# A change to a kernel

A Trainium2 kernel in Tile for eight cores. Each change is traced through the code before it is run; then its result is given, and at the end why.

## The inputs

From the reference program:

~~~python
D_MODEL = 1024
BATCH = 1
SEQ = 512
DEPTH = 1
NSA_HEADS = 8
NSA_KV_GROUPS = 2
NSA_HEAD_DIM = 64
NSA_WIDTH = NSA_HEADS * NSA_HEAD_DIM
NSA_KV_WIDTH = NSA_KV_GROUPS * NSA_HEAD_DIM
CMP_LEN = 32
CMP_STRIDE = 16
CMP_HIDDEN = 256
SEL_BLOCK = 64
SEL_TOPN = 16
WINDOW = 512
Q_BLOCK = 128
ROPE_THETA = 500000.0
ROPE_DIM = NSA_HEAD_DIM // 4
RET_HEADS = 4
RET_QK_DIM = 128
RET_V_DIM = 256
RET_QK_WIDTH = RET_HEADS * RET_QK_DIM
RET_V_WIDTH = RET_HEADS * RET_V_DIM
RET_CHUNK = 128
RET_ROPE_BASE = 10000.0
RMS_EPS = 1e-6
GN_EPS = 1e-6
PROJ_SIZES = (
    NSA_WIDTH,
    NSA_KV_WIDTH,
    NSA_KV_WIDTH,
    NSA_KV_WIDTH,
    NSA_KV_WIDTH,
    NSA_KV_WIDTH,
    NSA_KV_WIDTH,
    NSA_HEADS * 3,
    NSA_WIDTH,
    RET_QK_WIDTH,
    RET_QK_WIDTH,
    RET_V_WIDTH,
    RET_V_WIDTH,
    D_MODEL,
    D_MODEL,
)
PROJ_TOTAL = sum(PROJ_SIZES)
kernel_name = "hybrid_nsa_retention_gated_block"
_drawn_inputs = setup_float32
def setup_float32(seed: int = 0) -> dict:
    key = jax.random.key(0)
    ks = jax.random.split(key, 16)
    f32 = jnp.float32
    nrm = lambda k, shape, fan_in: jax.random.normal(k, shape, f32) * (fan_in ** -0.5)
    cmp_in = CMP_LEN * NSA_HEAD_DIM
    return {
        "x": jax.random.normal(ks[0], (BATCH, SEQ, D_MODEL), f32),
        "norm_pre": 1.0 + 0.05 * jax.random.normal(ks[1], (D_MODEL,), f32),
        "w_in": nrm(ks[2], (D_MODEL, PROJ_TOTAL), D_MODEL),
        "b_nsa_gate": 0.1 * jax.random.normal(ks[3], (NSA_HEADS * 3,), f32),
        "cmp_pe_k": 0.02 * jax.random.normal(ks[4], (CMP_LEN, NSA_HEAD_DIM), f32),
        "cmp_w1_k": nrm(ks[5], (cmp_in, CMP_HIDDEN), cmp_in),
        "cmp_w2_k": nrm(ks[6], (CMP_HIDDEN, NSA_HEAD_DIM), CMP_HIDDEN),
        "cmp_pe_v": 0.02 * jax.random.normal(ks[7], (CMP_LEN, NSA_HEAD_DIM), f32),
        "cmp_w1_v": nrm(ks[8], (cmp_in, CMP_HIDDEN), cmp_in),
        "cmp_w2_v": nrm(ks[9], (CMP_HIDDEN, NSA_HEAD_DIM), CMP_HIDDEN),
        "w_nsa_o": nrm(ks[10], (NSA_WIDTH, D_MODEL), NSA_WIDTH),
        "w_ret_o": nrm(ks[11], (RET_V_WIDTH, D_MODEL), RET_V_WIDTH),
        "w_out": nrm(ks[12], (D_MODEL, D_MODEL), D_MODEL),
        "norm_post": 1.0 + 0.05 * jax.random.normal(ks[13], (D_MODEL,), f32),
    }
def setup_float32(seed=0):
    import zlib
    import numpy as np
    out = dict(_drawn_inputs(seed))
    spreads = {}
    factors = {'b_nsa_gate': 8.0, 'cmp_pe_k': 64.0, 'cmp_pe_v': 8.0}
    for name, (base, spread) in spreads.items():
        noise = np.random.default_rng([zlib.crc32(name.encode()), seed]).standard_normal(out[name].shape)
        drawn = base * np.exp(spread * noise) if base else spread * noise
        out[name] = __import__('jax').numpy.asarray(drawn.astype(out[name].dtype))
    for name, factor in factors.items():
        out[name] = (out[name] * factor).astype(out[name].dtype)
    return out
def setup_inputs():
    return {k: jnp.asarray(v).astype(jnp.bfloat16) for k, v in setup_float32(0).items()}
~~~

## The kernel

This version passes the check below.

~~~python
import math
import numpy as np
import ml_dtypes
from concourse import mybir
import concourse.bass as bass
from concourse.libnrt import PhysicalAddress, get_dma_mask_from_physical, logical_to_physical_core_id
BF = mybir.dt.bfloat16
F32 = mybir.dt.float32
ALU = mybir.AluOpType
AF = mybir.ActivationFunctionType
AX = mybir.AxisListType
NEG = -1.0e30
ORDER = """
poa0 g1_00 g1_03 g1_02 g1_01 wm g1_11 g1_10 qc1 g1_13 qc0 g1_12 qc3 pr2_0 pr2_1 ro0 qc2 pr2_2 pr2_3 pr2_4 pr2_5 pr2_6 ro1 pr2_7 pr3_0 pr3_1 pr3_2
pr3_3 pr3_4 kvb pr3_5 pr3_6 pr3_7 pr0_0 pr0_1 pe1 pr0_2 pr0_3 pr0_4 pr0_5 pr0_6 pr0_7 u1 pr1_0 pr1_1 pr1_2 pr1_3 pr1_4 pr1_5 pr1_6 pr1_7 pv0_0 pv0_1
pv0_2 pe0 tqr3 pps pv0_3 pv0_4 pv0_5 peT pv0_6 pv0_7 pv1_0 u0 pv1_1 pv1_2 pv1_3 pv1_4 pv1_5 pv1_6 pv1_7 pv2_0 pv2_1 pv2_2 pv2_3 pv2_4 rq pv2_5 tqr2
tqr1 tqr0 pv2_6 pv2_7 pv3_0 CC qkT pv3_1 pv3_2 tqn KK VV tcn qkx qT tk pb0_0 pb0_1 pb0_2 pb0_3 cT pb0_4 pb0_5 pb0_6 pb0_7 pb1_0 pb1_1 pb1_2 pb1_3
pb1_4 pb1_5 pb1_6 pb1_7 pb2_0 KT pb2_1 pb2_2 pb2_3 pb2_4 pb2_5 kc0 kc1 pb2_6 pb2_7 pb3_0 pb3_1 pb3_2 pb3_3 pb3_4 pb3_5 pb3_6 pb3_7 pv3_3 pv3_4 pv3_5
th pv3_6 gl pv3_7 aSp0 gs1 vr zs rS0 gs2 mx0 rS1 rS2 mx1 ex0 wm ph rd1 ex1 rl0 rd2 dg0 rl1 rd0 aT0 dg1 aSp1 cp0 ge1 pz_0 pz_1 aT1 mx2 PV0 ge2 rpv cp1
ge3 mx3 hib ex2 pz_2 bst pz_3 ex3 pz_4 pz_5 rl2 pz_6 mv dg2 pz_7 rl3 hg aSp2 esb dg3 tz aT2 mx4 pk cp2 pm0_0 mx5 pm0_1 ex4 kcT vc aT3 zsT ex5 Sc PV2
pm0_2 rl4 cp3 mc pm0_3 dg4 rl5 rn aSp3 dg5 PV3 pm0_4 mx6 aT4 rw nmr mx7 pm0_5 ex6 Sx pm0_6 cp4 ex7 pm0_7 rl6 Pc pm1_0 pc dg6 mt0 PV4 aT5 pm1_1 rl7 cp5
pm1_2 dg7 pm1_3 mw0 Lc emb0 PV5 on3 aT6 pm1_4 on0 rc pm1_5 pm1_6 on1 on2 pm1_7 Pn wn tob cp6 mt1 wn tpc obT PV6 aT7 PV1 PcT mw1 cp7 obb emb1 wn PV7 wn
wn wn poc gpb oa eg0 wn wn toa gpo yb2 oaT1 oaT0 yb3 oab eg1 yb0 mb1 yb1 eop mb0 wm wm ya0 ya1 ma0 mT0 ma1 mTx mT1 wm wm wm wm wm wm wm wm wm pf0 pf1
""".split()
def input_shard_spec():
    return {"x": (None, ("core_a", "core_b", "hbm"), None)}
def _consts():
    p = np.arange(128)
    ident = np.eye(128)
    cm = np.where(p[None, :] <= p[:, None], 0.0, NEG)
    c = np.arange(32)
    cmpm = np.zeros((128, 4, 32))
    valid = np.zeros((128, 4))
    for b in range(4):
        t = b * 128 + p
        cmpm[:, b, :] = np.where((c[None, :] * 16 + 31 <= t[:, None]) & (c[None, :] < 31), 0.0, NEG)
        valid[:, b] = (t >= 31)
    cA = np.concatenate([ident, cm, cmpm.reshape(128, 128), valid], axis=1).astype(ml_dtypes.bfloat16)
    pos = np.arange(512, dtype=np.float64)
    rinv = 1.0 / (10000.0 ** np.linspace(0.0, 1.0, 64))
    ra = pos[:, None] * rinv[None, :]
    cosr = np.cos(ra).reshape(4, 128, 64).transpose(1, 0, 2)
    sinr = np.sin(ra).reshape(4, 128, 64).transpose(1, 0, 2)
    ropeR = np.concatenate([cosr, -sinr, sinr], axis=2).astype(ml_dtypes.bfloat16)
    ninv = 1.0 / (500000.0 ** (np.arange(0, 16, 2) / 16.0))
    na = pos[:, None] * ninv[None, :]
    cosn = np.cos(na).reshape(4, 128, 8).transpose(1, 0, 2)
    sinn = np.sin(na).reshape(4, 128, 8).transpose(1, 0, 2)
    cc = np.concatenate([cosn, cosn], axis=2)
    ss = np.concatenate([-sinn, sinn], axis=2)
    ropeN = np.zeros((8, 128, 4, 2, 4, 16))
    for v in range(8):
        for s in range(4):
            col = 96 * v + 32 * s
            if s == 3 or (col % 64 == 0 and (col // 64) % 4 < 2):
                ropeN[v, :, :, 0, s, :] = cc
                ropeN[v, :, :, 1, s, :] = ss
            else:
                ropeN[v, :, :, 0, s, :] = 1.0
    logg = np.log(1.0 - 2.0 ** (-5.0 - np.arange(4)))
    f = np.arange(512)
    dec = np.zeros((4, 128, 512))
    d = f[None, :] - p[:, None]
    for h in range(4):
        dec[h] = np.where(d >= 0, np.exp(np.maximum(d, 0) * logg[h]), 0.0) * (128.0 ** -0.5)
    return (cA, ropeR.reshape(128, 4 * 192), ropeN.astype(ml_dtypes.bfloat16).reshape(8, 128, 512),
            dec.astype(ml_dtypes.bfloat16))
def kernel(tc, ins, outs):
    nc = tc.nc
    cA_d, rR_d, rN_d, dec_d = _consts()
    cA_t = nc.inline_tensor(cA_d, name="cA_tab")
    rR_t = nc.inline_tensor(rR_d, name="rR_tab")
    rN_t = nc.inline_tensor(rN_d, name="rN_tab")
    dec_t = nc.inline_tensor(dec_d, name="dec_tab")
    sp = nc.sync
    pid = sp.partition_id()
    pidv = nc.vector.partition_id()
    x, w = ins["x"], ins["w_in"]
    wt = w.rearrange("(k p) c -> p k c", p=128)
    SYNC = mybir.DependencyInfo(mybir.DependencyClass.Sync, mybir.DependencyReason.DATA)
    def after(late, early):
        tc.add_manual_dep(late.ins, early.ins.name, SYNC, reason="order loads and sends")
    with tc.sbuf_pool(name="sb", bufs=1) as sb, \
         tc.psum_pool(name="psm", bufs=1) as psm:
        def bank(name, tag, dt=F32, shape=None):
            return psm.tile(shape or [128, 512 if dt is F32 else 1024], dt, name=name, tag=tag)
        ET = mybir.EngineType
        man = tc.manual_schedule(engines={ET.PE, ET.Activation, ET.DVE, ET.Pool, ET.SP})
        man.__enter__()
        gp8 = sb.tile([8, 128], BF, name="gp8")
        cA = sb.tile([128, 388], BF, name="cA")
        ident, cmask, valid = cA[:, 0:128], cA[:, 128:256], cA[:, 384:388]
        xs = sb.tile([64, 1024], BF, name="xs")
        sp.dma_start(out=xs[:], in_=x[0, :, :])
        nc.scalar.dma_start(out=cA[:], in_=cA_t[:, :])
        wA = sb.tile([128, 8, 288], BF, name="wA")
        wV = sb.tile([128, 8, 128], BF, name="wV")
        wG = sb.tile([128, 8, 67], BF, name="wG")
        wZ = sb.tile([128, 8, 128], BF, name="wZ")
        wM = sb.tile([128, 8, 256], BF, name="wM")
        g = pid // 4
        h = pid // 2
        i4 = pid % 4
        def wl(dst, off, n):
            return sp.dma_start(out=dst, in_=wt[:, :, bass.ds(off, n)])
        rN = sb.tile([128, 4, 2, 4, 16], BF, name="rN")
        wl(wA[:, :, 0:96], 512 + pid * 96, 96)
        wl(wA[:, :, 96:160], pid * 64, 64)
        wl(wA[:, :, 160:288], 1816 + (pid % 2) * 512 + h * 128, 128)
        rR = sb.tile([128, 4, 192], BF, name="rR")
        bg = sb.tile([128, 3], BF, name="bg")
        pe8 = sb.tile([32, 128], BF, name="pe8")
        eos = [sb.tile([128, 4, 512], BF, name=f"eo{q}") for q in range(2)]
        fin = (6, 9)
        mh = sb.tile([128, 4], F32, name="mh")
        nc.vector.memset(mh[:], -0.5)
        wz = sb.tile([128, 512], BF, name="wz")
        nc.vector.memset(wz[:], 0.0)
        for q in range(2):
            for _ in range(1):
                (nc.vector, nc.gpsimd)[q].memset(eos[q][:].rearrange("p r c -> p (r c)").bitcast(F32), 0.0)
        ones = sb.tile([1, 64], BF, name="ones")
        nc.vector.memset(ones[:], 1.0)
        pj = sb.tile([128, 1], BF, name="pj")
        nc.vector.tensor_copy(pj[:], wz[:, bass.ds(pidv // 4, 1)])
        nc.vector.tensor_copy(pj[:], wz[:, bass.ds(pidv // 2, 1)])
        nc.vector.tensor_copy(pj[:], wz[:, bass.ds(pidv % 2, 1)])
        nc.gpsimd.dma_start(out=gp8[:], in_=ins["norm_pre"].rearrange("(k p) -> k p", p=128))
        wj = sb.tile([128, 4], F32, name="wj")
        nc.scalar.activation(wj[:], mh[:], AF.Tanh)
        wps = bank("wps", "o")
        def warm(n):
            for _ in range(n):
                nc.tensor.matmul(wps[:], wz[:, 0:128], wz[:], start=True, stop=True)
        hTs = [sb.tile([128, 4, 8, 64], BF, name=f"hT{q}") for q in range(2)]
        ekv = sb.tile([128, 4, 8, 96], BF, name="ekv")
        ehid = sb.tile([128, 8, 32], BF, name="ehid")
        est = sb.tile([128, 8, 8], F32, name="est")
        em = [sb.tile([128, 8, 128], BF, name=f"em{a}") for a in range(2)]
        eob = sb.tile([128, 8, 128], BF, name="eob")
        eoa = sb.tile([128, 8, 128], BF, name="eoa")
        mTr = sb.tile([128, 4, 64], BF, name="mTr")
        eqk = sb.tile([128, 2, 512], BF, name="eqk")
        def hb(b, k):
            return hTs[k // 4][:, k % 4, 2 * b:2 * b + 2, :].rearrange("p r t -> p (r t)")
        def hall(k):
            return hTs[k // 4][:, k % 4].rearrange("p r t -> p (r t)")
        with tc.collective(replica_groups=[list(range(8))],
                           shared_outs=[hTs[0][:], hTs[1][:], ekv[:], ehid[:], est[:], em[0][:], em[1][:], eob[:], eoa[:], eqk[:], mTr[:]] + [eos[q][:] for q in range(2)], sems=15) as cc:
            def bcast(dst, src, i, **kw):
                n = cc.remote_dma_broadcast_einops(dst, src, remote_sem=cc.sems[i], **kw)
                trig = cc.last_trigger
                cc.wait_inc(cc.sems[i], n, acquire=[dst])
                return trig
            warm(7)
            ssq = sb.tile([64, 2], F32, name="ssq")
            junk = sb.tile([64, 1024], BF, name="junk")
            nc.scalar.activation(junk[:, 0:512], xs[:, 0:512], AF.Square, accum_out=ssq[:, 0:1])
            nc.vector.tensor_tensor_reduce(junk[:, 512:1024], xs[:, 512:1024], xs[:, 512:1024], 1.0, 1024e-6, ALU.mult, ALU.add, ssq[:, 1:2])
            ms = sb.tile([64, 1], F32, name="ms")
            nc.vector.tensor_scalar(ms[:], ssq[:, 0:1], ssq[:, 1:2], 1.0 / 1024, ALU.add, ALU.mult)
            r = sb.tile([64, 1], F32, name="r")
            nc.gpsimd.tensor_tensor(r[:], ms[:], mh[0:64, 0:1], ALU.pow)
            gps = bank("gps", "tp0", BF)
            nc.tensor.transpose(gps[:, 0:8], gp8[:], ident[0:8, 0:8])
            warm(2)
            gp = sb.tile([128, 8], F32, name="gp")
            nc.vector.tensor_copy(gp[:], gps[:, 0:8])
            xn = sb.tile([64, 1024], BF, name="xn")
            nc.vector.tensor_scalar(xn[:, 0:512], xs[:, 0:512], r[:], None, ALU.mult)
            nc.scalar.activation(xn[:, 512:1024], xs[:, 512:1024], AF.Copy, scale=r[:])
            hm = sb.tile([128, 8, 64], BF, name="hm")
            pairm = sb.tile([128, 128], F32, name="pairm")
            xo = sb.tile([128, 512], BF, name="xo")
            trig_h = []
            for q in range(2):
                tx = bank("tx", f"tp{1 - q}", BF, [128, 4, 64])
                for k in range(4):
                    nc.tensor.transpose(tx[:, k, :], xn[:, (4 * q + k) * 128:(4 * q + k + 1) * 128], ident[0:64, 0:64])
                nc.vector.tensor_tensor(hm[:, 4 * q:4 * q + 4, :], tx[:], gp[:, 4 * q:4 * q + 4].unsqueeze(2).to_broadcast([128, 4, 64]), ALU.mult)
                trig_h.append(bcast(hTs[q][:], hm[:, 4 * q:4 * q + 4, :], 7 + q, repeat="R p k t -> S p k R t"))
            for q in range(2):
                nc.vector.tensor_tensor(pairm[:, 64 * q:64 * q + 64], ident[:, 0:64], ident[:, 64:128], ALU.add)
                nc.scalar.copy(xo[64 * q:64 * q + 64, :], xs[:, 512 * q:512 * q + 512])
            warm(12)
            l2 = []
            l2.append(sp.dma_start(out=rN[:].rearrange("p b a s c -> p (b a s c)"), in_=rN_t[bass.ds(pid, 1), :, :].rearrange("o p c -> p (o c)")))
            l2.append(sp.dma_start(out=rR[:], in_=rR_t[:, :].rearrange("p (b c) -> p b c", b=4)))
            l2.append(wl(wV[:], 2840 + pid * 128, 128))
            dec = sb.tile([128, 512], BF, name="dec")
            l2.append(sp.dma_start(out=dec[:], in_=dec_t[bass.ds(h, 1), :, :].rearrange("o p c -> p (o c)")))
            l2.append(sp.dma_start(out=bg[:], in_=ins["b_nsa_gate"][bass.ds(pid * 3, 3)].partition_broadcast(128)))
            for q, s in enumerate("kv"):
                l2.append(sp.dma_start(out=pe8[:, 64 * q:64 * q + 64], in_=ins["cmp_pe_" + s][:, :]))
            gprow = sb.tile([1, 1024], BF, name="gprow")
            l2.append(sp.dma_start(out=gprow[:], in_=ins["norm_post"].rearrange("(o c) -> o c", o=1)))
            w1 = sb.tile([128, 32, 64], BF, name="w1")
            def w1l(q, nm_):
                return sp.dma_start(out=w1[64 * q:64 * q + 64, :, :],
                                    in_=ins[nm_].rearrange("(l d) c -> d l c", d=64)[:, :, bass.ds(i4 * 64, 64)])
            after(l2[0], trig_h[0])
            SB = {}
            def buf(name, shape, dt=BF):
                if name not in SB:
                    SB[name] = sb.tile(shape, dt, name=name)
                return SB[name]
            PB = {}
            def pb_(name, tag, dt=F32, shape=None):
                if name not in PB:
                    PB[name] = bank(name, tag, dt, shape)
                return PB[name]
            steps = {}
            def step(name):
                def reg(fn):
                    steps[name] = fn
                    return fn
                return reg
            def multi(names):
                def reg(fn):
                    for nm_, args in names:
                        steps[nm_] = (lambda args=args: fn(*args))
                    return fn
                return reg
            B4 = range(4)
            marks = {}
            l3 = []
            def ld(cost, d):
                l3.append((d, cost))
            w2 = sb.tile([128, 4, 64], BF, name="w2")
            ld(0.73, wl(wG[:, :, 0:64], 1304 + pid * 64, 64))
            ld(0.45, wl(wG[:, :, 64:67], 1280 + pid * 3, 3))
            for q, nm_ in enumerate(("cmp_w1_k", "cmp_w1_v")):
                ld(1.46, w1l(q, nm_))
            for q, s in enumerate("kv"):
                ld(0.18, sp.dma_start(out=w2[64 * q:64 * q + 64, :, :], in_=ins["cmp_w2_" + s].rearrange("(j p) d -> p j d", p=64)))
            ld(1.46, wl(wZ[:], 3864 + pid * 128, 128))
            ld(1.6, wl(wM[:], 4888 + pid * 256, 256))
            wro = sb.tile([128, 8, 512], BF, name="wro")
            wno = sb.tile([128, 4, 512], BF, name="wno")
            wou = sb.tile([128, 8, 1024], BF, name="wou")
            gpo = sb.tile([128, 512], BF, name="gpo")
            hc = pid % 2
            hn = (pid + 1) % 2
            for dst, nm_ in ((wro, "w_ret_o"), (wno, "w_nsa_o")):
                v_ = ins[nm_].rearrange("(r p) c -> p r c", p=128)
                for q in range(0, dst.shape[1], 2):
                    ld(0.79, sp.dma_start(out=dst[:, q:q + 2, :], in_=v_[:, q:q + 2, bass.ds(hc * 512, 512)]))
            v_ = ins["w_out"].rearrange("(r p) c -> p r c", p=128)
            for q in range(8):
                ld(0.79, sp.dma_start(out=wou[:, q:q + 1, :], in_=v_[:, bass.ds((hc if q < 4 else hn) * 4 + q % 4, 1), :]))
            kq = sb.tile([128, 4, 96], BF, name="kq")
            qkr = sb.tile([128, 4, 128], BF, name="qkr")
            prb = sb.tile([128, 4, 192], BF, name="prb")
            @multi([(f"g1_{hk}{b}", (hk, b)) for hk in range(2) for b in B4])
            def _(hk, b):
                pa = pb_(f"pa{b}", ("s0", "s1", "r", "tp0")[b])
                for k in range(4 * hk, 4 * hk + 4):
                    nc.tensor.matmul(pa[:, 0:96], hb(b, k), wA[:, k, 0:96], start=(k == 0), stop=(k == 7))
            @multi([(f"qc{b}", (b,)) for b in B4])
            def _(b):
                nc.scalar.copy(kq[:, b, :], PB[f"pa{b}"][:, 0:96])
            def rope(n4, bs, ss, nm_):
                sh = [128, n4.shape[1], n4.shape[2], 16]
                t1, t2 = buf("t1" + nm_, sh), buf("t2" + nm_, sh)
                last = nc.vector.tensor_tensor(t1[:], n4[:, :, :, 0:16], rN[:, bs, 0, ss], ALU.mult)
                nc.vector.tensor_tensor(t2[:, :, :, 0:8], n4[:, :, :, 8:16], rN[:, bs, 1, ss, 0:8], ALU.mult)
                nc.vector.tensor_tensor(t2[:, :, :, 8:16], n4[:, :, :, 0:8], rN[:, bs, 1, ss, 8:16], ALU.mult)
                nc.vector.tensor_tensor(n4[:, :, :, 0:16], t1[:], t2[:], ALU.add)
                return last
            @multi([(f"ro{p}", (p,)) for p in range(2)])
            def _(p):
                bs = slice(2 * p, 2 * p + 2)
                marks["ro"] = rope(kq[:, bs, :].rearrange("p b (s c) -> p b s c", s=3), bs, slice(0, 3), str(p))
            @step("rq")
            def _():
                rope(prb[:, :, 0:64].rearrange("p b (s c) -> p b s c", s=1), slice(0, 4), slice(3, 4), "q")
            @step("kvb")
            def _():
                bcast(ekv[:], kq[:], 0, repeat="R p b c -> S p b R c")
            qT = sb.tile([128, 512], BF, name="qT")
            cT = sb.tile([128, 512], BF, name="cT")
            @step("tqn")
            def _():
                t = pb_("tqn", "s0", BF)
                for b in B4:
                    for d in range(2):
                        nc.tensor.transpose(t[64 * d:64 * d + 64, b * 128:(b + 1) * 128], prb[:, b, 0:64], ident)
            @step("qT")
            def _():
                nc.scalar.activation(qT[:], PB["tqn"][:, 0:512], AF.Copy, scale=0.125)
            @step("tcn")
            def _():
                t = pb_("tcn", "tp1", BF)
                for b in B4:
                    nc.tensor.transpose(t[:, b * 128:(b + 1) * 128], CC[:, b].rearrange("p r c -> p (r c)"), ident)
            @step("cT")
            def _():
                nc.scalar.copy(cT[:], PB["tcn"][:, 0:512])
            peT = sb.tile([128, 32], BF, name="peT")
            @step("pps")
            def _():
                nc.tensor.transpose(pb_("pps", "tp1", BF)[:, 0:32], pe8[:], ident[0:32, 0:32])
            @step("gpb")
            def _():
                t = pb_("gpb", "tp1")
                for q in range(2):
                    nc.tensor.matmul(t[64 * q:64 * q + 64, :], ones[:], gprow[:, 512 * q:512 * q + 512], start=True, stop=True, skip_group_check=True)
            @step("gpo")
            def _():
                nc.scalar.copy(gpo[:], PB["gpb"][:])
            @step("peT")
            def _():
                nc.scalar.copy(peT[:], PB["pps"][:, 0:32])
            kcb = [sb.tile([128, 16, 31], BF, name=f"kcb{hf}") for hf in range(2)]
            @multi([(f"kc{hf}", (hf,)) for hf in range(2)])
            def _(hf):
                src = cT[:, hf * 16:hf * 16 + 496].rearrange("p (c l) -> p l c", l=16)
                (nc.vector if hf == 0 else nc.gpsimd).tensor_tensor(
                    kcb[hf][:], src, peT[:, hf * 16:hf * 16 + 16].unsqueeze(2).to_broadcast([128, 16, 31]), ALU.add)
            KK = sb.tile([128, 4, 2, 64], BF, name="KK")
            VV = sb.tile([128, 2, 4, 64], BF, name="VV")
            KT = sb.tile([128, 512], BF, name="KT")
            CC = sb.tile([128, 4, 2, 64], BF, name="CC")
            g4 = (pidv // 4) * 4
            kvv = ekv[:].rearrange("p b r c -> p b (r c)").rearrange("p b (w t g c) -> p b w t g c", w=3, t=2, g=2)
            gv = bass.ds(pidv // 4, 1)
            @step("KK")
            def _():
                nc.vector.tensor_copy(KK[:], kvv[:, :, 1:3, 0, gv, :].rearrange("p b w o c -> p b w (o c)"))
            @step("VV")
            def _():
                nc.vector.tensor_copy(VV[:].rearrange("p r b c -> p b r c"), kvv[:, :, 1:3, 1, gv, :].rearrange("p b w o c -> p b w (o c)"))
            @step("CC")
            def _():
                nc.vector.tensor_copy(CC[:], kvv[:, :, 0, :, gv, :].rearrange("p b t o c -> p b t (o c)"))
            @step("tk")
            def _():
                t = pb_("tk", "tp0", BF)
                for b in B4:
                    nc.tensor.transpose(t[:, b * 128:(b + 1) * 128], KK[:, b].rearrange("p r c -> p (r c)"), ident)
            @step("KT")
            def _():
                nc.scalar.copy(KT[:], PB["tk"][:, 0:512])
            zs = sb.tile([128, 4, 64], BF, name="zs")
            vr = sb.tile([128, 4, 128], BF, name="vr")
            gl = sb.tile([128, 4, 3], F32, name="gl")
            gsg = sb.tile([128, 4, 3], F32, name="gsg")
            zsT = sb.tile([128, 512], BF, name="zsT")
            ms_ = sb.tile([128, 2, 576], BF, name="ms_")
            def proj(name, tag, n, lhs, rhs):
                @multi([(f"{name}_{k}", (k,)) for k in range(8)])
                def _(k):
                    nc.tensor.matmul(pb_(name, tag)[:, 0:n], lhs(k), rhs(k), start=(k == 0), stop=(k == 7))
            def projb(name, n, tags, w):
                per = 4 // len(tags)
                for b in B4:
                    @multi([(f"{name}{b}_{k}", (k,)) for k in range(8)])
                    def _(k, b=b):
                        t = pb_(f"{name}{b // per}", tags[b // per], F32, [128, per, n])
                        nc.tensor.matmul(t[:, b % per, :], hb(b, k), w(k), start=(k == 0), stop=(k == 7), skip_group_check=True)
            projb("pr", 192, ("pj0", "pj1"), lambda k: wA[:, k, 96:288])
            projb("pv", 128, ("pj1",), lambda k: wV[:, k, :])
            projb("pb", 67, ("pj0",), lambda k: wG[:, k, :])
            proj("pz", "pj1", 512, lambda k: wZ[:, k, :], hall)
            for a in range(2):
                proj(f"pm{a}", f"pj{a}", 512, lambda k, a=a: wM[:, k, a * 128:(a + 1) * 128], hall)
            @multi([(f"pe{p}", (p,)) for p in range(2)])
            def _(p):
                nc.scalar.copy(prb[:, 2 * p:2 * p + 2, :], PB[f"pr{p}"][:])
            @multi([(f"u{p}", (p,)) for p in range(2)])
            def _(p):
                bs = slice(2 * p, 2 * p + 2)
                u, v = buf(f"u{p}", [128, 2, 2, 64]), buf(f"v{p}", [128, 2, 2, 64])
                s4 = prb[:, bs, 64:192].rearrange("p b (s c) -> p b s c", s=2)
                nc.vector.tensor_tensor(u[:], s4, rR[:, bs, 0:64].unsqueeze(2).to_broadcast([128, 2, 2, 64]), ALU.mult)
                for q in range(2):
                    nc.vector.tensor_tensor(v[:, :, q, :], s4[:, :, 1 - q, :], rR[:, bs, 64 + 64 * q:128 + 64 * q], ALU.mult)
                nc.vector.tensor_tensor(qkr[:, bs, :].rearrange("p b (s c) -> p b s c", s=2), u[:], v[:], ALU.add)
            @step("th")
            def _():
                nc.scalar.activation(buf("th", [128, 4, 64], F32)[:], PB["pb0"][:, :, 0:64], AF.Tanh, scale=0.5)
            @step("zs")
            def _():
                nc.vector.scalar_tensor_tensor(zs[:], SB["th"][:], 1.0, PB["pb0"][:, :, 0:64], ALU.add, ALU.mult)
            @step("vr")
            def _():
                nc.scalar.copy(vr[:], PB["pv0"][:])
            @step("gl")
            def _():
                nc.vector.tensor_tensor(gl[:], PB["pb0"][:, :, 64:67], bg[:].unsqueeze(1).to_broadcast([128, 4, 3]), ALU.add)
            @step("gs1")
            def _():
                nc.scalar.activation(gsg[:], gl[:], AF.Tanh, scale=0.5)
            @step("gs2")
            def _():
                nc.vector.tensor_scalar(gsg[:], gsg[:], 0.5, 0.5, ALU.mult, ALU.add)
            @step("tz")
            def _():
                nc.scalar.activation(buf("tzb", [128, 512], F32)[:], PB["pz"][:], AF.Tanh, scale=0.5)
            @step("zsT")
            def _():
                nc.vector.scalar_tensor_tensor(zsT[:], SB["tzb"][:], 1.0, PB["pz"][:], ALU.add, ALU.mult)
            @multi([(f"mt{a}", (a,)) for a in range(2)])
            def _(a):
                nc.scalar.activation(ms_[:, a, 0:512], PB[f"pm{a}"][:], AF.Tanh, scale=0.5)
            @multi([(f"mw{a}", (a,)) for a in range(2)])
            def _(a):
                nc.vector.tensor_copy(ms_[:, a, 512:576], ms_[:, a, 0:64])
            def win(t):
                ap = t
                d = ap.ap
                return bass.AP(ap.tensor, ap.offset, [list(v) for v in d[:-1]] + [[64, 8], [1, 128]])
            emC = sb.tile([128, 2, 2, 2, 128], BF, name="emC")
            @multi([(f"emb{a}", (a,)) for a in range(2)])
            def _(a):
                bcast(em[a][:], win(ms_[:, a]), (3, 14)[a], rearrange="R p S t -> S p R t")
            @multi([(f"eg{a}", (a,)) for a in range(2)])
            def _(a):
                nc.vector.tensor_copy(emC[:, :, :, a, :], em[a][:].rearrange("p (x h r) t -> p x h r t", x=2, h=2)[:, :, bass.ds(pidv % 2, 1)].rearrange("p x o r t -> p x (o r) t"))
            L = sb.tile([128, 4, 2], F32, name="L")
            nmx = sb.tile([128, 8], F32, name="nmx")
            U = [(qb, r_) for qb in (3, 2, 1, 0) for r_ in range(2)]
            U8 = [(i,) + u for i, u in enumerate(U)]
            def each(p):
                return multi([(f"{p}{u[0]}", u) for u in U8])
            @multi([(f"aSp{j}", (j,)) for j in B4])
            def _(j):
                pr = U8[2 * j:2 * j + 2]
                for i, qb, r_ in pr:
                    n = (qb + 1) * 128
                    s_ = slice(64 * r_, 64 * r_ + 64)
                    nc.tensor.matmul(pb_(f"S{i}", f"s{i % 2}")[:, 0:n], qT[s_, qb * 128:n], KT[s_, 0:n], start=True, stop=False, skip_group_check=True)
                for i, qb, r_ in pr:
                    nc.tensor.matmul(PB[f"S{i}"][:, qb * 128:(qb + 1) * 128], ident, cmask, start=False, stop=True, skip_group_check=True)
            @each("mx")
            def _(i, qb, r_):
                nc.vector.tensor_reduce(nmx[:, i:i + 1], PB[f"S{i}"][:, 0:(qb + 1) * 128], AX.X, ALU.max, negate=True)
            @each("ex")
            def _(i, qb, r_):
                n = (qb + 1) * 128
                nc.scalar.activation(buf(f"P{i}", [128, n])[:], PB[f"S{i}"][:, 0:n], AF.Exp, bias=nmx[:, i:i + 1], accum_out=L[:, qb, r_:r_ + 1])
            rl = sb.tile([128, 8], F32, name="rl")
            @each("rl")
            def _(i, qb, r_):
                nc.vector.reciprocal(rl[:, i:i + 1], L[:, qb, r_:r_ + 1])
            @each("dg")
            def _(i, qb, r_):
                nc.gpsimd.tensor_scalar(buf(f"D{i}", [128, 128])[:], ident, gsg[:, qb, 1 + r_:2 + r_], rl[:, i:i + 1], ALU.mult, ALU.mult)
            @each("aT")
            def _(i, qb, r_):
                t = pb_(f"T{i}", "tp0")
                for kb in range(qb + 1):
                    nc.tensor.matmul(t[:, kb * 128:(kb + 1) * 128], SB[f"P{i}"][:, kb * 128:(kb + 1) * 128], SB[f"D{i}"][:], start=True, stop=True, skip_group_check=True)
            @each("cp")
            def _(i, qb, r_):
                n = (qb + 1) * 128
                if i >= 4:
                    nc.vector.tensor_copy(buf(f"PT{i}", [128, n])[:], PB[f"T{i}"][:, 0:n])
                else:
                    nc.scalar.copy(buf(f"PT{i}", [128, n])[:], PB[f"T{i}"][:, 0:n])
            @step("poa0")
            def _():
                poa = pb_("poa", "o", F32, [128, 8, 64])
                nc.tensor.matmul(poa[:, 0:4].rearrange("p b c -> p (b c)"), wz[:, 0:128], wz[:, 0:256], start=True, stop=False, skip_group_check=True)
            @each("PV")
            def _(i, qb, r_):
                for kb in range(qb + 1):
                    nc.tensor.matmul(PB["poa"][:, qb, :], SB[f"PT{i}"][:, kb * 128:(kb + 1) * 128], VV[:, r_, kb, :], start=False, stop=(kb == qb), skip_group_check=True)
            qkT = sb.tile([128, 512], BF, name="qkT")
            qrT, krT = eqk[:, 0, :], eqk[:, 1, :]
            @multi([(f"tqr{b}", (b,)) for b in B4])
            def _(b):
                nc.tensor.transpose(pb_("tq", "r", BF)[:, b * 128:(b + 1) * 128], qkr[:, b, :], ident)
            @step("qkT")
            def _():
                marks["qkT"] = nc.scalar.copy(qkT[:], PB["tq"][:, 0:512])
            @step("qkx")
            def _():
                for arm in tc.SwitchCoreId([ET.Pool], n=256):
                    rank = arm.logical % 8
                    inc = 0
                    for other in (rank, rank ^ 1):
                        dphys = logical_to_physical_core_id(arm.logical - rank + other, arm.node_id_4 & 1, trn_type="TRN2")
                        pa_ = PhysicalAddress.from_phys(dphys)
                        cc.remote_dma(eqk[:, rank % 2, :], qkT[:], remote_sem=cc.sems[10], pid=pa_.pnc, routing_id=pa_.rid,
                                      dma_engine_mask=get_dma_mask_from_physical(arm.pa.phys, dphys))
                        inc += bin(get_dma_mask_from_physical(dphys, arm.pa.phys)).count("1")
                    cc.wait_inc(cc.sems[10], inc, acquire=[eqk[:]])
            groups = ((0,), (1,), (2, 3))
            def spots(gi):
                o = 0
                for jb in groups[gi]:
                    n = (4 - jb) * 128
                    yield jb, o, n
                    o += n
            @multi([(f"rS{gi}", (gi,)) for gi in range(3)])
            def _(gi):
                t = pb_(f"rs{gi}", ("r", "pj0", "pj1")[gi])
                for jb, o, n in spots(gi):
                    nc.tensor.matmul(t[:, o:o + n], krT[:, jb * 128:(jb + 1) * 128], qrT[:, jb * 128:512], start=True, stop=True, skip_group_check=True)
            @multi([(f"rd{gi}", (gi,)) for gi in range(3)])
            def _(gi):
                for jb, o, n in spots(gi):
                    nc.vector.tensor_tensor(buf(f"prt{jb}", [128, n])[:], PB[f"rs{gi}"][:, o:o + n], dec[:, 0:n], ALU.mult)
            bst = sb.tile([128, 4, 6], F32, name="bst")
            mv = sb.tile([128, 4, 2], F32, name="mv")
            @step("rpv")
            def _():
                po = pb_("po", "r", F32, [128, 4, 128])
                for ib in B4:
                    for jb in range(ib + 1):
                        nc.tensor.matmul(po[:, ib, :], SB[f"prt{jb}"][:, (ib - jb) * 128:(ib - jb + 1) * 128], vr[:, jb, :],
                                         start=(jb == 0), stop=(jb == ib), skip_group_check=True)
            @step("bst")
            def _():
                for ib in B4:
                    nc.vector.bn_stats(bst[:, ib, :], PB["po"][:, ib, :])
            @step("mv")
            def _():
                for ib in B4:
                    nc.vector.bn_aggr(mv[:, ib, :], bst[:, ib, :])
            @step("esb")
            def _():
                bcast(est[:], mv[:].rearrange("p b c -> p (b c)"), 2, repeat="R p c -> S p R c")
            s2 = sb.tile([128, 4, 2], F32, name="s2")
            dm = sb.tile([128, 4], F32, name="dm")
            va = sb.tile([128, 4], F32, name="va")
            rs = sb.tile([128, 4], F32, name="rs")
            nmr = sb.tile([128, 4], F32, name="nmr")
            on = [sb.tile([128, 128], BF, name=f"on{b}") for b in B4]
            obT = sb.tile([128, 576], BF, name="obT")
            @step("rn")
            def _():
                pv_ = est[:].rearrange("p (r q) (b c) -> p r q b c", q=2, c=2)[:, bass.ds(pidv // 2, 1)].rearrange("p o q b c -> p (o q) b c")
                nc.vector.tensor_tensor(s2[:], pv_[:, 0], pv_[:, 1], ALU.add)
                nc.vector.tensor_tensor(dm[:], pv_[:, 0, :, 0], pv_[:, 1, :, 0], ALU.subtract)
                nc.vector.scalar_tensor_tensor(dm[:], dm[:], 0.25, dm[:], ALU.mult, ALU.mult)
                nc.vector.tensor_scalar(va[:], s2[:, :, 1], 0.5, 1e-6, ALU.mult, ALU.add)
                nc.vector.tensor_tensor(va[:], va[:], dm[:], ALU.add)
            @step("rw")
            def _():
                nc.gpsimd.tensor_tensor(rs[:], va[:], mh[:], ALU.pow)
            @step("nmr")
            def _():
                nc.vector.tensor_scalar(nmr[:], s2[:, :, 0], -0.5, None, ALU.mult)
            pc = sb.tile([128, 4, 128], BF, name="pc")
            @step("pc")
            def _():
                nc.vector.tensor_tensor(pc[:], PB["po"][:], nmr[:].unsqueeze(2).to_broadcast([128, 4, 128]), ALU.add)
            @multi([(f"on{b}", (b,)) for b in B4])
            def _(b):
                nc.vector.tensor_scalar(on[b][:], pc[:, b, :], rs[:, b:b + 1], None, ALU.mult)
            @step("tob")
            def _():
                t = pb_("tob", "r", BF)
                for b in B4:
                    nc.tensor.transpose(t[:, b * 128:(b + 1) * 128], on[b][:], ident)
            @step("obT")
            def _():
                nc.vector.tensor_tensor(obT[:, 0:512], PB["tob"][:, 0:512], zsT[:], ALU.mult)
                marks["obT"] = nc.vector.tensor_copy(obT[:, 512:576], obT[:, 0:64])
            @step("obb")
            def _():
                bcast(eob[:], win(obT[:]), 4, rearrange="R p S t -> S p R t")
            hx = sb.tile([128, 31], F32, name="hx")
            h2 = sb.tile([128, 31], F32, name="h2")
            ht = sb.tile([128, 31], F32, name="ht")
            hid = sb.tile([128, 32], BF, name="hid")
            @step("ph")
            def _():
                ph = pb_("ph", "tp1")
                for l in range(32):
                    for q in range(2):
                        s_ = slice(64 * q, 64 * q + 64)
                        nc.tensor.matmul(ph[s_, 0:31], w1[s_, l, :], kcb[l // 16][s_, l % 16, :], start=(l == 0), stop=(l == 31), skip_group_check=True)
            @step("ge1")
            def _():
                c0 = math.sqrt(2.0 / math.pi)
                marks["ge"] = nc.vector.tensor_copy(hx[:], PB["ph"][:, 0:31])
                nc.vector.tensor_tensor(h2[:], hx[:], hx[:], ALU.mult)
                nc.vector.tensor_scalar(h2[:], h2[:], 0.044715 * c0, c0, ALU.mult, ALU.add)
                nc.vector.tensor_tensor(h2[:], h2[:], hx[:], ALU.mult)
                nc.vector.tensor_scalar(hx[:], hx[:], 0.5, None, ALU.mult)
                nc.vector.memset(hid[:, 31:32], 0.0)
            @step("ge2")
            def _():
                nc.scalar.activation(ht[:], h2[:], AF.Tanh)
            @step("ge3")
            def _():
                nc.vector.scalar_tensor_tensor(hid[:, 0:31], ht[:], 1.0, hx[:], ALU.add, ALU.mult)
            @step("hib")
            def _():
                bcast(ehid[:], hid[:], 1, repeat="R p c -> S p R c")
            hg = sb.tile([128, 4, 32], BF, name="hg")
            kcT = sb.tile([64, 32], BF, name="kcT")
            vc = sb.tile([32, 64], BF, name="vc")
            mc = sb.tile([128, 4], F32, name="mc")
            Sx = sb.tile([128, 4, 32], F32, name="Sx")
            Pc = sb.tile([128, 4, 32], F32, name="Pc")
            Pn = sb.tile([128, 4, 32], BF, name="Pn")
            Lc = sb.tile([128, 4], F32, name="Lc")
            rc = sb.tile([128, 4], F32, name="rc")
            PcT = sb.tile([32, 512], BF, name="PcT")
            @step("hg")
            def _():
                nc.vector.tensor_copy(hg[:], ehid[:, bass.ds(g4, 4), :])
            @step("pk")
            def _():
                pk = pb_("pk", "tp1")
                for j in range(4):
                    nc.tensor.matmul(pk[0:64, 0:32], w2[0:64, j, :], hg[0:64, j, :], start=(j == 0), stop=(j == 3), skip_group_check=True)
                for j in range(4):
                    nc.tensor.matmul(pk[0:32, 64:128], hg[64:128, j, :], w2[64:128, j, :], start=(j == 0), stop=(j == 3), skip_group_check=True)
            @step("kcT")
            def _():
                nc.vector.tensor_copy(kcT[:], PB["pk"][0:64, 0:32])
            @step("vc")
            def _():
                nc.vector.tensor_copy(vc[:], PB["pk"][0:32, 64:128])
            @step("Sc")
            def _():
                Sc = pb_("Sc", "tp1", F32, [128, 4, 32])
                nc.tensor.matmul(Sc[:].rearrange("p b c -> p (b c)"), ident, cA[:, 256:384], start=True, stop=False, skip_group_check=True)
                for qb in B4:
                    nc.tensor.matmul(Sc[:, qb, :], qT[0:64, qb * 128:(qb + 1) * 128], kcT[:], start=False, stop=(qb == 3), skip_group_check=True)
            @step("mc")
            def _():
                nc.vector.tensor_reduce(mc[:], PB["Sc"][:], AX.X, ALU.max)
            @step("Sx")
            def _():
                nc.vector.tensor_tensor(Sx[:], PB["Sc"][:], mc[:].unsqueeze(2).to_broadcast([128, 4, 32]), ALU.subtract)
            @step("Pc")
            def _():
                nc.scalar.activation(Pc[:], Sx[:], AF.Exp)
            @step("Lc")
            def _():
                nc.vector.tensor_reduce(Lc[:], Pc[:], AX.X, ALU.add)
            @step("rc")
            def _():
                nc.vector.reciprocal(rc[:], Lc[:])
                nc.vector.tensor_tensor(rc[:], rc[:], valid, ALU.mult)
                nc.vector.tensor_tensor(rc[:], rc[:], gsg[:, :, 0], ALU.mult)
            @step("Pn")
            def _():
                nc.vector.tensor_tensor(Pn[:], Pc[:], rc[:].unsqueeze(2).to_broadcast([128, 4, 32]), ALU.mult)
            @step("tpc")
            def _():
                t = pb_("tpc", "tp1", BF)
                for qb in B4:
                    nc.tensor.transpose(t[0:32, qb * 128:(qb + 1) * 128], Pn[:, qb, :], ident)
            @step("PcT")
            def _():
                nc.scalar.copy(PcT[:], PB["tpc"][0:32, 0:512])
            @step("poc")
            def _():
                for qb in B4:
                    nc.tensor.matmul(PB["poa"][:, qb, :], PcT[:, qb * 128:(qb + 1) * 128], vc[:], start=False, stop=True, skip_group_check=True)
            oa = sb.tile([128, 4, 64], BF, name="oa")
            oaT = sb.tile([128, 576], BF, name="oaT")
            @step("oa")
            def _():
                nc.vector.tensor_tensor(oa[:], PB["poa"][:, 0:4], zs[:], ALU.mult)
            @step("toa")
            def _():
                t = pb_("toa", "tp0", BF)
                for qb in B4:
                    for d in range(2):
                        nc.tensor.transpose(t[64 * d:64 * d + 64, qb * 128:(qb + 1) * 128], oa[:, qb], ident)
                for d in range(2):
                    nc.tensor.transpose(t[64 * d:64 * d + 64, 512:576], oa[0:64, 0], ident[0:64, 0:64])
            @step("oaT0")
            def _():
                nc.scalar.copy(oaT[:, 0:256], PB["toa"][:, 0:256])
            @step("oaT1")
            def _():
                nc.vector.tensor_copy(oaT[:, 256:576], PB["toa"][:, 256:576])
            @step("oab")
            def _():
                bcast(eoa[:], win(oaT[:]), 5, rearrange="R p S t -> S p R t")
            emf = emC[:].rearrange("p x r a t -> p x (r a) t")
            @multi([(f"yb{c}", (c,)) for c in B4])
            def _(c):
                yb = pb_(f"yb{c // 2}", f"s{c // 2}", F32, [128, 2, 128])
                for R in range(8):
                    nc.tensor.matmul(yb[:, c % 2, :], wro[:, R, c * 128:(c + 1) * 128], eob[:, R, :], start=(R == 0), stop=(R == 7), skip_group_check=True)
            @step("eop")
            def _():
                nc.vector.tensor_copy(eoa[64:128, 0::2, :], eoa[64:128, 1::2, :])
            mb = sb.tile([128, 4, 128], BF, name="mb")
            ma = [sb.tile([128, 4, 64], BF, name=f"ma{q}") for q in range(2)]
            mT = [sb.tile([128, 4, 64], BF, name=f"mT{q}") for q in range(2)]
            tsl = (slice(64, 128), slice(0, 64))
            @multi([(f"mb{q}", (q,)) for q in range(2)])
            def _(q):
                cs = slice(2 * q, 2 * q + 2)
                nc.vector.scalar_tensor_tensor(mb[:, cs], emf[:, 1, cs], 1.0, PB[f"yb{q}"][:], ALU.add, ALU.mult)
            @multi([(f"ya{q}", (q,)) for q in range(2)])
            def _(q):
                ya = pb_(f"ya{q}", ("pj0", "r")[q], F32, [128, 4, 64])
                for c in B4:
                    for R in range(4):
                        nc.tensor.matmul(ya[:, c, :], wno[:, R, c * 128:(c + 1) * 128], eoa[:, 2 * R, tsl[q]], start=(R == 0), stop=(R == 3), skip_group_check=True)
            @multi([(f"ma{q}", (q,)) for q in range(2)])
            def _(q):
                nc.vector.scalar_tensor_tensor(ma[q][:], emf[:, 0, :, tsl[q]], 1.0, PB[f"ya{q}"][:], ALU.add, ALU.mult)
            @multi([(f"mT{q}", (q,)) for q in range(2)])
            def _(q):
                nc.vector.tensor_tensor(mT[q][:], ma[q][:], mb[:, :, tsl[q]], ALU.add)
            @step("mTx")
            def _():
                for arm in tc.SwitchCoreId([ET.Pool], n=256):
                    rank = arm.logical % 8
                    def phys(r_):
                        return logical_to_physical_core_id(arm.logical - rank + r_ % 8, arm.node_id_4 & 1, trn_type="TRN2")
                    dphys = phys(rank + 1)
                    pa_ = PhysicalAddress.from_phys(dphys)
                    cc.remote_dma(mTr[:], mT[0][:], remote_sem=cc.sems[13], pid=pa_.pnc, routing_id=pa_.rid,
                                  dma_engine_mask=get_dma_mask_from_physical(arm.pa.phys, dphys))
                    inc = bin(get_dma_mask_from_physical(phys(rank + 7), arm.pa.phys)).count("1")
                    cc.wait_inc(cc.sems[13], inc, acquire=[mTr[:]])
            @multi([(f"pf{q}", (q,)) for q in range(2)])
            def _(q):
                pf = pb_("pf", "tp1")
                for j in B4:
                    for hf in range(2):
                        nc.tensor.matmul(pf[64 * hf:64 * hf + 64, :], (mT[1], mTr)[q][:, j, :], wou[:, 4 * q + j, hf * 512:(hf + 1) * 512],
                                         start=(q == 0 and j == 0), stop=(q == 1 and j == 3), skip_group_check=True)
            def wm():
                nc.tensor.matmul(PB["poa"][:, 4:8].rearrange("p b c -> p (b c)"), wz[:, 0:128], wz[:, 0:256], start=True, stop=True, skip_group_check=True)
            steps["wm"] = wm
            @step("wn")
            def _():
                nc.tensor.matmul(pb_("wps3", "s0")[:, 0:256], wz[:, 0:128], wz[:, 0:256], start=True, stop=True, skip_group_check=True)
            for nm_ in ORDER:
                steps[nm_]()
            after(l3[0][0], marks["ro"])
            after(l3[3][0], marks["qkT"])
            n_fast = len(l3) - 10
            for i in range(1, len(l3)):
                j, tot = i, l3[i][1]
                while j > 0 and tot < (4.5 if i < n_fast else 3.2):
                    j -= 1
                    tot += l3[j][1]
                if j > 0:
                    after(l3[i][0], l3[j][0])
            pf = PB["pf"]
            fss = sb.tile([128, 1], F32, name="fss")
            fj = sb.tile([128, 512], F32, name="fj")
            nc.scalar.activation(fj[:], pf[:], AF.Square, accum_out=fss[:])
            pq = bank("pq", "o")
            nc.tensor.matmul(pq[:, 0:1], pairm[:], fss[:], start=True, stop=True)
            ft = sb.tile([128, 512], F32, name="ft")
            nc.vector.tensor_tensor(ft[:, 0:256], pf[:, 0:256], gpo[:, 0:256], ALU.mult)
            fm = sb.tile([128, 1], F32, name="fm")
            nc.vector.tensor_scalar(fm[:], pq[:, 0:1], 1.0 / 1024, 16e-6, ALU.mult, ALU.add)
            nc.vector.tensor_tensor(ft[:, 256:512], pf[:, 256:512], gpo[:, 256:512], ALU.mult)
            fr = sb.tile([128, 1], F32, name="fr")
            nc.gpsimd.tensor_tensor(fr[:], fm[:], mh[:, 0:1], ALU.pow)
            res = sb.tile([128, 512], BF, name="res")
            for c in range(2):
                cs = slice(256 * c, 256 * c + 256)
                nc.vector.scalar_tensor_tensor(res[:, cs], ft[:, cs], fr[:], xo[:, cs], ALU.mult, ALU.add)
            for arm in tc.SwitchCoreId([mybir.EngineType.Pool], n=256):
                rank = arm.logical % 8
                base = arm.logical - rank
                def phys(r_):
                    return logical_to_physical_core_id(base + r_, arm.node_id_4 & 1, trn_type="TRN2")
                dphys = phys(0)
                pa_ = PhysicalAddress.from_phys(dphys)
                for c in range(2):
                    if rank != 0:
                        cc.remote_dma(eos[rank // 4][:, rank % 4, 256 * c:256 * c + 256], res[:, 256 * c:256 * c + 256], remote_sem=cc.sems[fin[rank // 4]], pid=pa_.pnc, routing_id=pa_.rid,
                                      dma_engine_mask=get_dma_mask_from_physical(arm.pa.phys, dphys))
                if rank == 0:
                    for q in range(2):
                        inc = sum(bin(get_dma_mask_from_physical(phys(4 * q + j), dphys)).count("1") for j in range(4) if q or j)
                        cc.wait_inc(cc.sems[fin[q]], 2 * inc, acquire=[eos[q][:]])
        sp.dma_start(out=outs[0][0, 0:64].rearrange("t (q c) -> q t c", q=2), in_=res[:])
        for q in range(2):
            n0 = 1 - q
            ov = outs[0][0, 256 * q + 64 * n0:256 * q + 256].rearrange("(r t) (q c) -> q t r c", t=64, q=2)
            for q2 in range(2):
                (sp if q2 == 0 else nc.scalar).dma_start(out=ov[q2], in_=eos[q][64 * q2:64 * q2 + 64, n0:4])
        man.__exit__(None, None, None)
~~~

## The check

Each version is built for the chip and then run in the instruction-level simulator with its race detector on. The run must end, and the outputs must be finite and agree with the reference within bounds. A version can fail by a data race, a semaphore race, a deadlock, NaN or inf, wrong values, a read of memory that it has not written, or a refusal by the build. The simulator fills memory that was never written with NaN and refuses most reads of bytes that still belong to an earlier tile. Tile gives a tile its slot at its first write; tiles of one tag take their slots in the order in which the code first writes them, while other ready work may be reordered; a deadlock over slots is found when the kernel is built.

## Change 1, to the kernel above

~~~diff
--- before.py
+++ after.py
@@ -20,7 +20,7 @@
 ge3 mx3 hib ex2 pz_2 bst pz_3 ex3 pz_4 pz_5 rl2 pz_6 mv dg2 pz_7 rl3 hg aSp2 esb dg3 tz aT2 mx4 pk cp2 pm0_0 mx5 pm0_1 ex4 kcT vc aT3 zsT ex5 Sc PV2
 pm0_2 rl4 cp3 mc pm0_3 dg4 rl5 rn aSp3 dg5 PV3 pm0_4 mx6 aT4 rw nmr mx7 pm0_5 ex6 Sx pm0_6 cp4 ex7 pm0_7 rl6 Pc pm1_0 pc dg6 mt0 PV4 aT5 pm1_1 rl7 cp5
 pm1_2 dg7 pm1_3 mw0 Lc emb0 PV5 on3 aT6 pm1_4 on0 rc pm1_5 pm1_6 on1 on2 pm1_7 Pn wn tob cp6 mt1 wn tpc obT PV6 aT7 PV1 PcT mw1 cp7 obb emb1 wn PV7 wn
-wn wn poc gpb oa eg0 wn wn toa gpo yb2 oaT1 oaT0 yb3 oab eg1 yb0 mb1 yb1 eop mb0 wm wm ya0 ya1 ma0 mT0 ma1 mTx mT1 wm wm wm wm wm wm wm wm wm pf0 pf1
+wn wn poc gpb oa eg0 wn wn toa gpo yb2 oaT1 yb3 oab eg1 yb0 mb1 yb1 mb0 wm wm wm wm ya0 ya1 ma0 mT0 mTx ma1 mT1 wm wm wm wm wm wm wm wm pf0 pf1
 """.split()
 def input_shard_spec():
     return {"x": (None, ("core_a", "core_b", "hbm"), None)}
@@ -668,12 +668,9 @@
                         nc.tensor.transpose(t[64 * d:64 * d + 64, qb * 128:(qb + 1) * 128], oa[:, qb], ident)
                 for d in range(2):
                     nc.tensor.transpose(t[64 * d:64 * d + 64, 512:576], oa[0:64, 0], ident[0:64, 0:64])
-            @step("oaT0")
-            def _():
-                nc.scalar.copy(oaT[:, 0:256], PB["toa"][:, 0:256])
             @step("oaT1")
             def _():
-                nc.vector.tensor_copy(oaT[:, 256:576], PB["toa"][:, 256:576])
+                nc.vector.tensor_copy(oaT[:], PB["toa"][:, 0:576])
             @step("oab")
             def _():
                 bcast(eoa[:], win(oaT[:]), 5, rearrange="R p S t -> S p R t")
@@ -683,9 +680,6 @@
                 yb = pb_(f"yb{c // 2}", f"s{c // 2}", F32, [128, 2, 128])
                 for R in range(8):
                     nc.tensor.matmul(yb[:, c % 2, :], wro[:, R, c * 128:(c + 1) * 128], eob[:, R, :], start=(R == 0), stop=(R == 7), skip_group_check=True)
-            @step("eop")
-            def _():
-                nc.vector.tensor_copy(eoa[64:128, 0::2, :], eoa[64:128, 1::2, :])
             mb = sb.tile([128, 4, 128], BF, name="mb")
             ma = [sb.tile([128, 4, 64], BF, name=f"ma{q}") for q in range(2)]
             mT = [sb.tile([128, 4, 64], BF, name=f"mT{q}") for q in range(2)]
@@ -698,8 +692,9 @@
             def _(q):
                 ya = pb_(f"ya{q}", ("pj0", "r")[q], F32, [128, 4, 64])
                 for c in B4:
-                    for R in range(4):
-                        nc.tensor.matmul(ya[:, c, :], wno[:, R, c * 128:(c + 1) * 128], eoa[:, 2 * R, tsl[q]], start=(R == 0), stop=(R == 3), skip_group_check=True)
+                    for R in range(8):
+                        hs = slice(64 * (R % 2), 64 * (R % 2) + 64)
+                        nc.tensor.matmul(ya[:, c, :], wno[hs, R // 2, c * 128:(c + 1) * 128], eoa[hs, R, tsl[q]], start=(R == 0), stop=(R == 7), skip_group_check=True)
             @multi([(f"ma{q}", (q,)) for q in range(2)])
             def _(q):
                 nc.vector.scalar_tensor_tensor(ma[q][:], emf[:, 0, :, tsl[q]], 1.0, PB[f"ya{q}"][:], ALU.add, ALU.mult)
~~~

### Trace

1. Hunks, in order.
 - ORDER: `oaT0` and `eop` leave; two `wm` are added ahead of `ya0`, which now has four; `mTx` goes before `ma1`; eight `wm` precede `pf0` instead of nine.
 - `oaT0` step removed. `oaT1` now copies `oaT[:]` from `PB["toa"][:, 0:576]` on VectorE.
 - `eop` step removed (VectorE write to `eoa[64:128, 0::2, :]`).
 - `ya`: eight matmuls per `c`, K=64, with `hs` alternating 0:64 and 64:128. Banks are `pj0` for `ya0` and `r` for `ya1`.

2. Names. Every name left in ORDER must exist in `steps`. `oaT0` and `eop` are gone from both places, and `oaT1`, `mTx`, `ma1` and `wm` remain. Nothing dangles.

3. Is `oaT` whole before `oab`? `toa` writes columns 0:512 by four blocks times two halves, then 512:576 from `oa[0:64, 0]`. That is 576 columns on 128 partitions. The copy reads 576 of a 1024-column bf16 bank. The PSUM source is one tensor input and the output is bf16 in SBUF, both legal for VectorE. `win(oaT[:])` reads up to 7*64+128 = 576. Complete.

4. Removing the ScalarE copy takes away one reader of `toa`; the next ScalarE work does not use `oaT`. `oab` now depends on VectorE alone, through the tracked tile `oaT`. No wait is lost.

5. What does `eoa` hold without `eop`? Rank R sends its window S to core S, so slot R holds head R's 64 dims in rows 0:64 and again in rows 64:128, because `toa` writes both values of `d`. Formerly `eop` put head 2R+1 into the upper half of slot 2R. Now:
 - R=0: `hs`=0:64, `wno[0:64, 0]`, weight rows 0..63, head 0.
 - R=3: `hs`=64:128, `wno[64:128, 1]`, weight rows 192..255, head 3.
 - R=7: `hs`=64:128, `wno[64:128, 3]`, weight rows 448..511, head 7.

 Each head meets its own weight rows once. The arithmetic agrees with the old sum.

6. Who orders the remote write of `eoa` before the matmul? `bcast(eoa[:], ..., 5, ...)` ends in `cc.wait_inc(cc.sems[5], n, acquire=[eoa[:]])`, so TensorE depends on the acquired tile directly, the form that `eob` and `yb` use. Semaphore 5 keeps its one count and one wait.

7. `mTx` before `ma1`: `mTx` sends `mT[0]`, written by `mT0` just before, while `ma1` and `mT1` write `ma[1]` and `mT[1]`. `mTr` is acquired before `pf1`. No operand is shared, and the Pool wait does not sit in front of any Pool work that `ma1` needs.

8. Moved `wm`: they write `poa[:, 4:8]` in bank `o`. The last VectorE read of that bank, `oa`, comes earlier in ORDER and is tracked per bank. `pq` takes tag `o` after the last `wm`. The changed count alters timing only.

9. Operands of the new `ya` matmul. Stationary is `wno[hs, R//2, 128 columns]`, K=64, M=128; moving is `eoa[hs, R, 64 tokens]`. Both start at partition 0 or both at 64, a permitted tile position. The output `ya[:, c, :]` covers 128 partitions and 64 fp32 columns. One `c` takes 256 bytes, all four take 1 KiB, so every matmul of a `ya` tile writes one bank.

10. Accumulation flags: R=0 has `start`, R=7 has `stop`. For c=1 the `start` clears the bank's bits, but c=0 is already complete if the writes land in issue order. Taken in sequence, the sums are right.

11. Do they land in sequence across `hs`? R=0 uses array rows 0:64, R=1 rows 64:128, R=2 rows 0:64 again. They are two row tiles of one tiling mode (64 rows by 128 columns), addressing identical columns and all four quadrants of one bank. The Trainium skill, under PSUM, states that different row tiles cannot access the same bank at the same time, that software must order them, and that for TensorE writes of one tiling mode it measured the collision error at four or more fp32 columns. Here there are 64.

12. Does a line order R=1 after R=0? Both are on TensorE with no other engine between them. Tile gives two TensorE instructions queue order only, which is enough except across row tiles. Its rule asks for a separate PSUM tile per row tile; `pb_(f"ya{q}", ...)` gives both one tile. Matmuls of disjoint row groups start about 4 ns apart, so R=1 overlaps R=0. By hand for `c`=0: R=0/R=1 overlap, R=3/R=4 again, R=6/R=7 at the end. No line closes this.

13. How do the other row-split matmuls fare? `aSp` sends its two halves to `s0` and `s1`, two banks. `ph` sends them to partitions 0:64 and 64:128, different quadrants. `pk` is the near case: `w2[0:64]` writes `pk[0:64, 0:32]`, then `hg[64:128]` writes `pk[0:32, 64:128]`, row tiles 0 and 64 in one bank and quadrant 0. There M is 64 and then 32, so the tiling modes differ, there is one changeover, and the columns are disjoint. `ya` instead has one mode, the same columns and a changeover at every matmul. `pk` leaves some doubt about how strictly the detector treats row tiles.

14. The old `ya` used K=128 over the full array, so no two row tiles existed; `eop` was what made that possible.

15. Weighing. Copying, head mapping, semaphores, names and order all hold. The one unclosed place is the `ya` step (`ya0` and `ya1` alike): accumulating matmuls from alternating row tiles into one bank with nothing between them. If the race detector follows row tiles, it is met at the second matmul of `ya0`, on every schedule, as a PSUM bank conflict. If it treats TensorE as one in-order stream, the values come out right and the version passes. The forecast is a bank conflict, with real doubt because of `pk`.

Verdict before the run: it fails with a data race (chance of passing: 45 in 100).

### Result

The version failed with a data race.

~~~text
concourse.bass_interp.WorkerRaceCondition: Worker process crashed during simulation: 1 (exit code 1), 2 (exit code 1), 4 (exit code 1), 5 (exit code 1), 6 (exit code 1), 7 (exit code 1)
Worker 1 raised bass_rust.PsumBankConflict: PSUM bank conflict (core 0): PE WRITE(ya0_1711) and the earlier PE WRITE(ya0_1711) both use PSUM bank 7, partitions 0-31, and nothing orders them: the earlier instruction is PE instruction #844 and engine PE is only synchronized with PE instructions through #770. PSUM collision: two Tensor Engine matmuls from different row tiles (stationary operands at SBUF partitions 0 and 64, tiling mode 64x128) write the same PSUM bank quadrant (partitions 0-127 and 0-127) without ordering. The PE array runs different row tiles of one tiling mode concurrently; on  [cut]
Prior Instruction I-1712 :  PE Matmult wait:S[DMAHOSTGEN3_88]>=48 out=[dt.float32@ya0_1711_set:[[256, 128], [1, 64]]] in=[dt.bfloat16@eoa_149_set+64:[[1024, 64], [1, 64]], dt.bfloat16@wno_235_set:[[2048, 64], [1, 128]]] start_tensor_calc=True stop_tensor_calc=False tile_size=(64, 128) tile_position=(0, 0) ldweights=False  layer=timed_kernel
Current Instruction I-1713 :  PE Matmult out=[dt.float32@ya0_1711_set:[[256, 128], [1, 64]]] in=[dt.bfloat16@eoa_149_set+65728:[[1024, 64], [1, 64]], dt.bfloat16@wno_235_set+131072:[[2048, 64], [1, 128]]] start_tensor_calc=False stop_tensor_calc=False tile_size=(64, 128) tile_position=(64, 0) ldweights=False  layer=timed_kernel
Prior Instruction Traceback:
File "kernel.py", line 730, in kernel
steps[nm_]()
File "kernel.py", line 221, in <lambda>
steps[nm_] = (lambda args=args: fn(*args))
File "kernel.py", line 697, in _
nc.tensor.matmul(ya[:, c, :], wno[hs, R // 2, c * 128:(c + 1) * 128], eoa[hs, R, tsl[q]], start=(R == 0), stop=(R == 7), skip_group_
~~~

## Trying a fix

Steps 11 and 12 found this fault. The message's two PE writes are R=0 and R=1 of `ya0_1711`, stationary partitions 0 and 64, mode 64x128, bank 7, with PE synchronized only through #770 before #844. The fix gives each row tile of `ya` its own bank; their sums must then be joined.

~~~diff
--- before.py
+++ after.py
@@ -691,12 +691,16 @@
             @multi([(f"ya{q}", (q,)) for q in range(2)])
             def _(q):
-                ya = pb_(f"ya{q}", ("pj0", "r")[q], F32, [128, 4, 64])
+                ys = (pb_(f"ya{q}", ("pj0", "r")[q], F32, [128, 4, 64]),
+                      pb_(f"yc{q}", ("pj1", "tp0")[q], F32, [128, 4, 64]))
                 for c in B4:
                     for R in range(8):
                         hs = slice(64 * (R % 2), 64 * (R % 2) + 64)
-                        nc.tensor.matmul(ya[:, c, :], wno[hs, R // 2, c * 128:(c + 1) * 128], eoa[hs, R, tsl[q]], start=(R == 0), stop=(R == 7), skip_group_check=True)
+                        nc.tensor.matmul(ys[R % 2][:, c, :], wno[hs, R // 2, c * 128:(c + 1) * 128], eoa[hs, R, tsl[q]], start=(R < 2), stop=(R >= 6), skip_group_check=True)
             @multi([(f"ma{q}", (q,)) for q in range(2)])
             def _(q):
-                nc.vector.scalar_tensor_tensor(ma[q][:], emf[:, 0, :, tsl[q]], 1.0, PB[f"ya{q}"][:], ALU.add, ALU.mult)
+                yo = buf(f"yo{q}", [128, 4, 64], F32)
+                nc.scalar.copy(yo[:], PB[f"yc{q}"][:])
+                nc.vector.tensor_tensor(yo[:], PB[f"ya{q}"][:], yo[:], ALU.add)
+                nc.vector.scalar_tensor_tensor(ma[q][:], emf[:, 0, :, tsl[q]], 1.0, yo[:], ALU.add, ALU.mult)
             @multi([(f"mT{q}", (q,)) for q in range(2)])
             def _(q):
~~~

Even heads now stay in `pj0` or `r`, odd heads in `pj1` or `tp0`, so each bank sees one row tile with its own start and stop. `pm1` and `toa`, the last users of the added tags, are read by `mt1` and `oaT1` before `ya0`. `yo` joins the sums in fp32 with one PSUM input per VectorE instruction. It costs 2 KiB per partition in all. Left as risks are SBUF space and a fault that the first one hid. Chance of passing: 88 in 100.

The patched version passed the check.

The run confirms that the two-bank form passes; it was not run on a chip. The patch cures the fault: `ya{q}` takes only row tile 0, `yc{q}` only row tile 64, and the sums meet through SBUF. It keeps the removal of `oaT0` and `eop`, but costs two more PSUM tiles, 2 KiB of SBUF per partition, and a ScalarE copy and a VectorE add for each `q`.

## Why change 1 failed

The deciding rule is the one on the Trainium skill's PSUM page: different row tiles of one tiling mode may not write one bank and quadrant at the same time, and software must order them. Before the change, contraction over all 128 partitions kept `ya` free of row tiles.

A chip would be affected: the same page reports this kind of pair, measured, as error 1004 at four or more fp32 columns per matmul; here there are 64. This kernel on a chip: not run.

The trace in hindsight. Steps 11 and 12 decided it.

Recounted: 576 columns, 7*64+128 = 576, weight rows for heads 0, 3 and 7, 256 bytes per `c`; all hold. Step 7 is loose in one phrase: if its "Pool wait" means `cc.wait_inc` in `mTx`, that call only declares the count and holds no engine, and later uses of `mTr` wait for it; the step's conclusion stands.

Step 15 left open whether the detector follows row tiles; the result settles that it does. Step 13's doubt over `pk` is narrower now: `pk` still stands in the patched version, and its pair is in modes of different column width, while the message speaks of "one tiling mode". That this is what spares `pk` is likely, not shown.

To carry over. When a full-height matmul accumulation is split into partition halves, check whether the halves become different row tiles of one tiling mode writing the same PSUM bank and quadrant; TensorE queue order does not order those.
